# A change to a kernel

A Trainium2 kernel in raw Bass. Each change is traced through the code before it is run; then its result is given, and at the end why.

## The inputs

From the reference program:

~~~python
D_MODEL = 2048
BATCH = 1
SEQ = 256
DEPTH = 2
N_MEM = 256
EPS = 1e-6
SC_WIDTH = 1024
SC_KERNEL = 3
SSD_HEADS = 32
SSD_HEAD_DIM = 64
SSD_WIDTH = SSD_HEADS * SSD_HEAD_DIM
SSD_STATE = 128
SSD_GROUPS = 4
SSD_CONV = 4
SSD_CHUNK = 128
SSD_CONV_DIM = SSD_WIDTH + 2 * SSD_GROUPS * SSD_STATE
DT_MIN = 0.001
DT_MAX = 0.1
MLA_HEADS = 16
MLA_Q_RANK = 768
MLA_KV_RANK = 512
MLA_NOPE = 128
MLA_ROPE = 64
MLA_V = 128
MLA_WIDTH = MLA_HEADS * MLA_V
ROPE_THETA = 10000.0
Q_BLOCK = 128
MEM_HEADS = 4
MEM_HEAD_DIM = 128
MEM_WIDTH = MEM_HEADS * MEM_HEAD_DIM
EVEN_SPLITS = (SC_WIDTH, SC_WIDTH, SC_WIDTH, SC_WIDTH,
               SSD_WIDTH, SSD_CONV_DIM, SSD_HEADS, MEM_WIDTH, MEM_WIDTH)
EVEN_IN = sum(EVEN_SPLITS)
EVEN_OUT = SC_WIDTH + SSD_WIDTH + MEM_WIDTH
ODD_SPLITS = (MLA_Q_RANK, MLA_KV_RANK, MLA_ROPE, MLA_WIDTH, MEM_WIDTH, MEM_WIDTH)
ODD_IN = sum(ODD_SPLITS)
ODD_OUT = MLA_WIDTH + MEM_WIDTH
DEPTH_2 = 1
CHUNK = 64
N_MIXERS = 4
D_FF = 4 * D_MODEL
LRU_C = 8.0
def setup_inputs(seed=0):
    out = dict(first_inputs(seed))
    for name, value in second_inputs(seed + 1).items():
        if name != "x":
            out[name + "_2"] = value
    return out
def setup_inputs(seed=0):
    import zlib
    import numpy as np
    out = dict(_drawn_inputs(seed))
    spreads = {}
    factors = {'mem_norm_w': 8.0,
     'ssd_conv_b': 4.463,
     'norm1_w': 4.374,
     'mla_q_norm_w': 8.0,
     'mla_kv_norm_w': 6.811,
     'norm2_2': 3.304,
     'final_norm_2': 2.883,
     'ret_gn_gain_2': 5.112}
    for name, (base, spread) in spreads.items():
        noise = np.random.default_rng([zlib.crc32(name.encode()), seed]).standard_normal(out[name].shape)
        drawn = base * np.exp(spread * noise) if base else spread * noise
        out[name] = __import__('jax').numpy.asarray(drawn.astype(out[name].dtype))
    for name, factor in factors.items():
        out[name] = (out[name] * factor).astype(out[name].dtype)
    return out
~~~

## The kernel

This version passes the check below. Parts that the changes do not touch are left out, as marked.

~~~python
from contextlib import ExitStack
import numpy as np
import concourse.bass as bass
from concourse import mybir
P = 128
T = 256
D = 2048
EPS = 1e-6
AHEAD = 2
HALF = 8
F32 = mybir.dt.float32
F32R = mybir.dt.float32r
# ... lines 13 to 42 left out
VEC = {}
# ... lines 44 to 48 left out
    VEC[_name] = (_at, _at + _n)
    _at += _n
NVEC = _at
CONST = {}
# ... lines 53 to 57 left out
class Count:
    def __init__(self, first, per=0, i=0):
        self.first, self.per, self.i = first, per, i
    def __call__(self, j, lead=0):
        return self.i * self.per + (self.first + j + lead)
    def slot(self, j, n):
        assert self.per % n == 0
        return (self.first + j) % n
    def half(self, j, h, lead=0):
        return self.i * (2 * self.per) + (2 * (self.first + j) + h + 1 + lead)
    def filled(self, j):
        assert self.per % 4 == 0
        return self.i * (self.per * 4) + 16 * ((self.first + j) // 4 + 1)
def build(nc, streams, w_dt, vecs, consts, mla_mask, ret_tab, ret_decay, pos, x, mem, out):
    ctx = ExitStack()
    with ctx:
# ... lines 74 to 77 left out
        NB = 2
# ... lines 79 to 81 left out
        hs = sb("hs", [P, 16, 2, T], F32R)
        ys = sb("ys", [P, 20, 2, T], F32R)
        lat = sb("lat", [P, 10, 2, T], F32R)
        xT = sb("xT", [P, 16, T])
        kv = sb("kv", [P, 2048])
# ... lines 87 to 89 left out
        vec = sb("vec", [P, NVEC])
        con = sb("con", [P, NCONST])
        GEN = 4610
        gen = sb("gen", [P, GEN])
        pj = ctx.enter_context(nc.psum_tensor("pj", [P, 2, 512], F32))
        mx = ctx.enter_context(nc.psum_tensor("mx", [P, 6, 512], F32))
        kv_spill = nc.dram_tensor("kv_spill", [2, P, 2048], F32).ap()
        x_spill = nc.dram_tensor("x_spill", [P, 16 * T], F32).ap()
        ident, ones, upto, after = (con[:, CONST[n][0]:CONST[n][1]] for n in ("ident", "ones", "upto", "after"))
        keys = kv[:, 0:1024].rearrange("p (n t) -> p n t", n=4)
        values = kv[:, 1024:2048].rearrange("p (m c) -> p m c", m=2)
        xflat = xT[:].rearrange("p a b -> p (a b)")
        def V(name, k=0):
            a = VEC[name][0] + k
            return vec[:, a:a + 1]
# ... lines 105 to 145 left out
        evacuated = sem("evacuated")
        names = """mem_rows x_rows tables mem_squares mem_var mem_rsqrt mem_scaled x_squares x_var x_rsqrt x_scaled
            transposed part_hi part_taken v_rows v_rows_taken kv_spilled kv_free kv_loaded gate_tanh
            y_gate dt_logits dt_exp_in dt_exp dt_ready dte_logits dte_ready x_tile x_square
            x_spilled x_loaded acc_ready stat_ready var_ready rsqrt_ready h_hi h_ready conv_begun
            conv_done conv_tanh bc_ready cb_ready cb_taken brow_ready seg_rhs seg_ready decay_ready
# ... lines 152 to 158 stand in the diff
            fin_scale fin_rows fin_act fin_dve out_done""".split()
        S = {n: sem(n) for n in names}
        block = ctx.enter_context(nc.Block())
        total_panels = p0
        def run(engine, name, body, first=0):
            n = PHASES[name][1]
            last = n - 1 if name == ORDER[-1] else n
            if last - first == 1:
                body(first)
            else:
                with engine.Fori(first, last) as i:
                    body(i)
            if last < n:
                body(last)
        NORM = {"ssd": 0, "b_latent": 4, "kv": 5, "q": 6, "b_final": 7, "b_ret": 8, "ret_a": 9, "ret_b": 13, "b_mlp": 17,
# ... lines 174 to 208 left out
        cosT, sinT, krA, krB, latr = carve(0, [256, 256, 256, 256, 2560])
        lraw = latr.rearrange("p (a t) -> p a t", a=10)
        lnv, lny, lnt, lrstd = carve(3584, [256] * 4)
        mq_m, mz_m, mt_m, vh_m, p_m, pt_m = carve(GEN, [512, 512, 512, 512, 1024, 1024])
        lsq = xflat[:, 0:2560].rearrange("p (a t) -> p a t", a=10)
        norm_q = lnv, lny, lnt, lrstd
        norm_kv = [xflat[:, 2560 + 256 * k:2816 + 256 * k] for k in range(4)]
        rope_t = xflat[:, 3584:3840]
        qn_, kn_, vt_, vrow_, zz_, zt_, qr, qro = carve(1024, [512] * 6 + [256] + [256])
        mask, s_, pt_ = carve(GEN + 2048, [384, 768, 768])
        qn, kn, vtm = ([w[:, 0:256], w[:, 256:512]] for w in (qn_, kn_, vt_))
# ... lines 220 to 256 left out
        def _(pool):
            pool.nop().then_inc(S["kv_free"], 1)
            def spill(i):
                pool.wait_ge(S["v_rows_taken"], i * 4 + 4)
                pool.dma_start(kv_spill[i], kv[:]).then_inc(S["kv_spilled"], 16)
                pool.wait_ge(S["kv_spilled"], i * 16 + 16)
                pool.nop().then_inc(S["kv_free"], 1)
            run(pool, "mem", spill)
# ... lines 265 to 270 left out
            pool.wait_ge(S["y_ssd"], 16)
            pool.dma_start(xflat[:, 2048:], x_spill[:, 2048:]).then_inc(S["x_loaded"], 16)
            pool.wait_ge(S["y_mem"], 4)
            pool.dma_start(kv[:], kv_spill[0]).then_inc(S["kv_loaded"], 16)
            pool.dma_start(pos_i, pos).then_inc(S["pos_loaded"], 16)
# ... lines 276 to 281 stand in the diff
            pool.wait_ge(S["x_loaded"], 48)
            def mla_body(i):
                pool.wait_ge(evacuated, outputs("mla", i)(2, 1 + NB))
                for h in range(4):
                    a, b = 32 * h, 32 * (h ^ 1)
                    ins = nc.gpsimd.tensor_tensor(qro[a:a + 32], qr[b:b + 32], sinT[b:b + 32], ALU.mult)
                ins.then_inc(S["rope_turned"], 1)
            run(pool, "mla", mla_body)
# ... lines 290 to 300 left out
        def _(act):
            A = nc.scalar.activation
            def split(name, i, j, h):
                it = part(name, i, j, h)
                if it:
                    c, p, s, a, b = it
                    act.wait_ge(loaded[c.slot(p, 4)], c.filled(p))
                    if h == 0 or (name in ("out0", "out1") and j % 2 == 0):
                        act.wait_ge(half_started, c.half(p - 2, h, 1))
                    A(w_hi[:, s, 0:b - a, :], raw[:, c.slot(p, 4), a:b, :], ACT.Copy).then_inc(hi_ready, 1)
            def copy_half(name, i, o, weight=1):
                c = outputs(name, i)
                act.wait_ge(output_ready, c(o, 1))
                A(half[:, c.slot(o, NB)], pj[:, c.slot(o, NB), 0:T], ACT.Copy).then_inc(half_copied, weight)
            def rsqrt(k, v, y, weight=1):
                nc.scalar.preload_act_table_set(LOG_EXP)
                act.wait_ge(S["var_ready"], k)
                A(y, v, ACT.Ln)
                act.drain()
                A(y, y, ACT.Exp, scale=-0.5).then_inc(S["rsqrt_ready"], weight)
            act.dma_start(vec[:], vecs).then_inc(S["tables"], 16)
# ... lines 322 to 327 left out
            def row_rsqrt(k, var, rsqrt_):
# ... lines 329 to 332 left out
                A(rs4[:, 2 * k:2 * k + 2], rs4[:, 2 * k:2 * k + 2], ACT.Exp, scale=-0.5).then_inc(S[rsqrt_], 1)
            def hi_columns(g, dst, w):
                act.wait_ge(S["transposed"], g + 1)
                for u in range(2):
                    c = 2 * (g % 8) + u
                    A(dst[:, c, 0], mx[:, g % 6, T * u:T * (u + 1)], ACT.Copy, scale=V(w, c)).then_inc(S["part_hi"], 1)
# ... lines 339 to 343 left out
            for s in range(4):
                act.wait_ge(loaded[s // 2], 16)
                A(w_hi[:, s], raw[:, s // 2, HALF * (s % 2):HALF * (s % 2) + HALF], ACT.Copy).then_inc(hi_ready, 1)
# ... lines 347 to 367 left out
            def value_rows(i, n):
                act.wait_ge(S["v_rows"], i * 4 + n + 1)
                A(values[:, :, 128 * n:128 * n + 128], mx[:, n, 0:256].rearrange("p (m c) -> p m c", m=2),
                  ACT.Copy).then_inc(S["v_rows_taken"], 1)
# ... lines 372 to 395 left out
            def residual(name, ppo):
                gains, column_gain = NEXT.get(name, ([], None))
                def body(i):
                    for j in range(len(PHASES[name][0])):
# ... lines 400 to 404 left out
                        if j % ppo == ppo - 1:
# ... lines 406 to 411 left out
                            if column_gain:
                                A(hs[:, i * 4 + o, 0], xT[:, i * 4 + o], ACT.Copy,
                                  scale=dyn(column_gain, i, o)).then_inc(S["h_hi"], 1)
# ... lines 415 to 425 left out
            def ssd_body(i):
                O = outputs("ssd", i)
                M = Count(0, 1, i)
                for j in range(12):
                    if 2 <= j <= 7:
                        w = VEC["ssd_conv"][0] + 5 * (j - 2)
                        act.wait_ge(evacuated, O(j - 1, 1 + NB))
                        A(th[j % 2], cp[j % 2][:, 0:256], ACT.Identity, scale=vec[:, bass.ds(i * 30 + w, 1)],
                          bias=vec[:, bass.ds(i * 30 + (w + 4), 1)]).then_inc(S["conv_begun"], 1)
# ... lines 435 to 440 left out
                    if j == 5:
                        act.wait_ge(S["mem_pt"], M(0, 1))
                        A(pt_s, mx[:, 4], ACT.Copy).then_inc(S["mem_pt_copied"], 1)
                    if j == 5:
                        act.wait_ge(S["cb_ready"], i * 1 + 1)
                        A(brow, mx[:, 0, 256:384], ACT.Copy).then_inc(S["brow_ready"], 1)
# ... lines 447 to 449 left out
                    if j >= 8:
                        act.wait_ge(evacuated, O(j - 1, 1 + NB))
                        A(sz[:, j - 8], cp[j % 2][:, 3:259], ACT.Tanh, scale=0.5).then_inc(S["z_tanh"], 1)
                    if j == 10:
                        act.wait_ge(S["state_ready"], i * 1 + 1)
                        A(state, mx[:, 5], ACT.Copy).then_inc(S["state_copied"], 1)
# ... lines 456 to 461 left out
                    if 2 <= j <= 7:
                        act.wait_ge(S["conv_done"], i * 6 + (j - 1))
                        A(th[j % 2], cv[j % 2], ACT.Tanh).then_inc(S["conv_tanh"], 1)
# ... lines 465 to 467 left out
                    if j == 11:
                        nc.scalar.preload_act_table_set(EXP_TANH)
                        act.wait_ge(evacuated, O(11, 1 + NB))
                        A(th0, cv0, ACT.Tanh, scale=0.5).then_inc(S["mz_tanh"], 1)
                    split("ssd", i, j, 1)
                for n in range(4):
                    act.wait_ge(S["ssd_y"], i * 4 + n + 1)
                    A(ys[:, i * 4 + 4 + n, 0], xs[:, n], ACT.Copy).then_inc(S["y_ssd_hi"], 1)
# ... lines 476 to 478 left out
            def latent_body(i):
                for j in range(4):
                    split("latent", i, j, 0)
                    if i == 0 and j == 0:
                        rsqrt(NORM["b_latent"] + 1, nv, ny)
# ... lines 484 to 487 left out
            act.wait_ge(S["angle_ready"], 1)
            A(sinT, ang, ACT.Sin)
            A(cosT, ang, ACT.Sin, scale=0.5)
            act.drain().then_inc(S["sin_ready"], 1)
            for j in range(3):
                if j == 2:
                    act.wait_ge(S["x_spilled"], 32)
                    act.wait_ge(S["latent_ready"], 1)
                    A(lsq, lraw, ACT.Square).then_inc(S["latent_squares"], 1)
# ... lines 497 to 528 stand in the diff
                                k = 2 * u + q
                                e = s_[:, 384 * u + a:384 * u + b]
# ... lines 531 to 544 stand in the diff
                        split("mla", i, j, 0)
                    elif j == 7:
                        copy_half("mla", i, 8, 2)
                    else:
                        copy_half("mla", i, j if j < 3 else j + 1)
                    split("mla", i, j, 1)
                act.wait_ge(evacuated, O(8, 2 + NB))
                A(zt_, zz_, ACT.Tanh, scale=0.5).then_inc(S["mla_tanh"], 1)
            run(act, "mla", mla_body)
            residual("out1", 2)
            def ret_body(name, first):
                def body(i, opening=False):
                    O = outputs(name, i)
                    for j in range(12):
# ... lines 559 to 566 left out
                        if j == 10:
# ... lines 568 to 570 left out
                            A(kv[:, 0:1024], o_psum, ACT.Copy).then_inc(S["ret_o"], 1)
                        if j >= 9:
                            n = j - 9
                            act.wait_ge(evacuated, O(j - 1, 1 + NB))
                            A(th_r[:, T * (n % 2):T * (n % 2) + T], sg_r[:, n], ACT.Tanh,
                              scale=0.5).then_inc(S["ret_tanh"], 1)
# ... lines 577 to 583 left out
                    act.wait_ge(evacuated, O(11, 1 + NB))
                    A(th_r[:, T:2 * T], sg_r[:, 3], ACT.Tanh, scale=0.5).then_inc(S["ret_tanh"], 1)
# ... lines 586 to 605 left out
            for g in range(1, 8, 2):
                act.wait_ge(S["fin_rows"], g + 1)
                A(rows[:, g // 4, 512 * (g % 4):512 * (g % 4) + 512], fin_bank(g), ACT.Copy,
                  scale=rstd[:, 256 + g // 4:257 + g // 4]).then_inc(S["fin_act"], 1)
        @block.vector
        def _(dve):
            v = nc.vector
            TT, TS, STT = v.tensor_tensor, v.tensor_scalar, v.scalar_tensor_tensor
            def split(name, i, j, h):
                it = part(name, i, j, h)
                if it:
                    c, p, s, a, b = it
                    dve.wait_ge(hi_ready, c.half(p, h))
                    TT(w_lo[:, s, 0:b - a, :], raw[:, c.slot(p, 4), a:b, :], w_hi[:, s, 0:b - a, :].bitcast(F32),
                       ALU.subtract).then_inc(split_ready, 1)
# ... lines 621 to 631 left out
            def hi_lo(dst, src):
                dve.drain()
                v.tensor_copy(dst[0], src)
                dve.drain()
                return TT(dst[1], src, dst[0].bitcast(F32), ALU.subtract)
            def newton(vv, y, t, out_, s=1.0):
                TT(t, y, y, ALU.mult)
                dve.drain()
                TT(t, t, vv, ALU.mult)
                dve.drain()
                TS(t, t, -0.5, 1.5, ALU.mult, ALU.add)
                dve.drain()
                ins = TT(out_, y, t, ALU.mult)
                dve.drain()
                return ins
            def variance(k, bank, n, vv, a=0, b=T):
                dve.wait_ge(S["stat_ready"], k)
                TS(vv, mx[:, bank, a:b], 1.0 / n, EPS, ALU.mult, ALU.add).then_inc(S["var_ready"], 1)
# ... lines 650 to 773 left out
            def residual(name, ppo, opp=1, x_all=None):
# ... lines 775 to 779 left out
                def body(i):
                    def column(gain, o):
                        return vec[:, bass.ds(i * 4 + (VEC[gain][0] + o), 1)]
                    for j in range(len(PHASES[name][0])):
# ... lines 784 to 796 left out
                        if j % ppo == ppo - 1 and gains:
# ... lines 798 to 800 left out
                            if column_gain:
                                dve.wait_ge(S["h_hi"], i * 4 + (SQ[name] + o + 1))
                                STT(out=hs[:, i * 4 + o, 1], in0=xT[:, i * 4 + o], scalar=column(column_gain, o),
                                    in1=hs[:, i * 4 + o, 0].bitcast(F32), op0=ALU.mult,
                                    op1=ALU.subtract).then_inc(S["h_ready"], 1)
# ... lines 806 to 812 left out
            def softmax_shift(M, heads, scores):
                for u in range(heads):
                    dve.wait_ge(S["mem_scores"], M(u, 1))
                    v.reduce_max(mstat[:, 4 * u:4 * u + 2], scores(u).rearrange("p (q k) -> p q k", q=2), AX.X)
# ... lines 817 to 819 left out
            def softmax_scale(M, heads, probs):
                for u in range(heads):
                    dve.wait_ge(S["mem_probs"], M(u, 1))
                    v.reciprocal(mstat[:, 4 * u + 2:4 * u + 4], mstat[:, 4 * u + 2:4 * u + 4])
                    dve.drain()
                    for q in range(2):
# ... lines 826 to 841 stand in the diff
            def ssd_body(i):
                w0 = VEC["ssd_conv"][0]
                M = Count(0, 1, i)
                xdt_v = [w.rearrange("p (h d) -> p h d", h=8) for w in xdt]
                nrm = [em[k // 2][:, 256 * (k % 2):256 * (k % 2) + 256] for k in range(4)]
                def conv(n):
                    src, t3, t2 = cp[n % 2], cv[n % 2], th[n % 2]
                    def w(k):
                        return vec[:, bass.ds(i * 30 + (w0 + 5 * n + k), 1)]
                    dve.wait_ge(S["conv_begun"], i * 6 + (n + 1))
                    STT(out=t3, in0=src[:, 1:257], scalar=w(1), in1=t2, op0=ALU.mult, op1=ALU.add)
                    dve.drain()
                    STT(out=t2, in0=src[:, 2:258], scalar=w(2), in1=t3, op0=ALU.mult, op1=ALU.add)
# ... lines 855 to 857 left out
                def silu(n):
                    dve.wait_ge(S["conv_tanh"], i * 6 + (n + 1))
                    dst = (bT, cT, xs[:, 0], xs[:, 1], xs[:, 2], xs[:, 3])[n]
# ... lines 861 to 880 left out
                for j in range(12):
# ... lines 882 to 891 left out
                    if j == 5:
                        dve.wait_ge(S["seg_ready"], i * 4 + 3)
                        TT(r0.rearrange("p (h d) -> p h d", h=8),
                           da[:, 1, bass.ds(i * 8, 8)].unsqueeze(2).to_broadcast([P, 8, 64]),
                           ones[:, 0:64].unsqueeze(1).to_broadcast([P, 8, 64]), ALU.mult).then_inc(S["eq_lhs"], 1)
# ... lines 897 to 901 left out
                    if j == 6:
                        dve.wait_ge(S["mem_pv"], M(0, 1))
# ... lines 904 to 952 left out
                dve.wait_ge(S["rsqrt_ready"], i * 1 + 1)
                newton(*nrm)
                dve.wait_ge(S["mz_tanh"], i * 1 + 1)
# ... lines 956 to 958 left out
                hi_lo((ys[:, i, 0], ys[:, i, 1]), cv1).then_inc(S["y_mem"], 1)
# ... lines 960 to 964 left out
                for n in range(4):
                    dve.wait_ge(S["y_ssd_hi"], i * 4 + n + 1)
                    TT(ys[:, i * 4 + 4 + n, 1], xs[:, n], ys[:, i * 4 + 4 + n, 0].bitcast(F32),
                       ALU.subtract).then_inc(S["y_ssd"], 1)
# ... lines 969 to 993 left out
            for cc in (c1, c2, c3):
                dve.drain()
                STT(out=ang, in0=kk_, scalar=-cc, in1=ang, op0=ALU.mult, op1=ALU.add)
            dve.drain()
            pi = float(np.nextafter(np.float32(np.pi), np.float32(0)))
            TS(ang, ang, pi, -pi, ALU.min, ALU.max).then_inc(S["angle_ready"], 1)
            dve.wait_ge(S["sin_ready"], 1)
            TT(cosT, cosT, cosT, ALU.mult)
            TS(sinT, sinT, V("sin_sign"), None, ALU.mult)
            dve.drain()
            TS(cosT, cosT, -2.0, 1.0, ALU.mult, ALU.add)
            dve.drain()
            for j in range(3):
# ... lines 1007 to 1063 stand in the diff
                        pm = pstat[:, 0:4].rearrange("p (u q) -> p u q", u=2)
                        v.reduce_max(pm[:, :, 0], s3[:, :, 0:128], AX.X)
# ... lines 1066 to 1071 stand in the diff
                        dve.drain()
                        for u in range(2):
                            for q, a, b in ((0, 0, 128), (1, 128, 384)):
                                k = 8 + 2 * u + q
# ... lines 1076 to 1083 stand in the diff
                        split("mla", i, j, 0)
                        dve.wait_ge(S["rope_turned"], i * 1 + 1)
                        TT(qr, qr, cosT, ALU.mult)
                        dve.drain()
                        TT(qr, qr, qro, ALU.add)
                        dve.drain().then_inc(S["qk_ready"], 1)
                    elif j == 7:
                        evac("mla", i, 8, zz_[:, 256:512], 2, scale=rstd[:, 0:T])
                    else:
                        evac("mla", i, j if j < 3 else j + 1,
# ... lines 1094 to 1099 stand in the diff
                dve.wait_ge(S["mla_pv"], i * 1 + 1)
# ... lines 1101 to 1107 stand in the diff
                dve.wait_ge(S["stat_ready"], NORM["b_ret"] + 1)
                TS(nv2[:, 258:516], mx[:, 0, 0:258], 1.0 / D, EPS, ALU.mult, ALU.add)
                TS(nt2[:, 0:258], mx[:, 0, 0:258], EPS / D, EPS * EPS, ALU.mult, ALU.add)
                dve.drain()
                STT(out=nv2[:, 0:258], in0=mx[:, 1, 0:258], scalar=1.0 / D, in1=nt2[:, 0:258], op0=ALU.mult,
                    op1=ALU.add)
                dve.drain().then_inc(S["var_ready"], 2)
            def ret_inverse():
                dve.wait_ge(S["rsqrt_ready"], NORM["b_ret"] + 1)
# ... lines 1117 to 1128 left out
            def ret_body(name, first):
                def body(i, opening=False):
# ... lines 1131 to 1148 left out
                    def gated(a, b):
                        dve.drain()
                        STT(out=o_r[:, a:b], in0=o_r[:, a:b], scalar=0.5, in1=sg_r[:, a:b], op0=ALU.mult, op1=ALU.mult)
                        yy = ys[:, bass.ds(i * 4 + a, b - a)]
# ... lines 1153 to 1157 left out
                    for j in range(12):
# ... lines 1159 to 1190 left out
                        dst = (rq[:, 0:256], rq[:, 256:512], rq[:, 0:256], rq[:, 256:512],
# ... lines 1192 to 1210 left out
            for b in range(FF_BLOCKS):
                def up_body(i, opening=False):
                    for j in range(4):
# ... lines 1214 to 1227 left out
                        yy = ys[:, i * 4 + j]
# ... lines 1229 to 1240 left out
        def _(pe):
            mm = nc.tensor.matmul
            def panel(name, i, j, pieces, before={}, mid={}, late=()):
                c, O = panels(name, i), outputs(name, i)
# ... lines 1245 to 1273 left out
            def tiles(src, a, b):
                return [src[:, k] for k in range(a, b)]
            def whole(name, i, j, src, before={}, mid={}):
                panel(name, i, j, [(j, tiles(src, 0, 16), 0, True, True, 1)], before, mid)
            def transpose_to(dst, src):
                return nc.tensor.transpose(dst, src, ident)
# ... lines 1280 to 1293 left out
            def mem_body(i):
                O = outputs("mem", i)
                def value_rows(n):
                    pe.wait_ge(evacuated, O(4 + n, 1 + NB))
                    for m in range(2):
                        ins = transpose_to(mx[:, n, 128 * m:128 * m + 128], vt[n % 2][:, 128 * m:128 * m + 128])
                    ins.then_inc(S["v_rows"], 1)
# ... lines 1301 to 1349 left out
            def two_panels(name, src, cut_, wait):
                c, O = panels(name, 0), outputs(name, 0)
# ... lines 1352 to 1381 left out
            def mem_scores(q_, key_, bank):
                for q in range(2):
                    ins = mm(mx[:, bank, T * q:T * q + T], q_[:, 128 * q:128 * q + 128], key_, start=True, stop=True)
                ins.then_inc(S["mem_scores"], 1)
            def mem_pt(probs, bank):
                for k in range(2):
                    for q in range(2):
                        ins = transpose_to(mx[:, bank, T * k + 128 * q:T * k + 128 * q + 128],
                                           probs[:, T * q + 128 * k:T * q + 128 * k + 128])
                ins.then_inc(S["mem_pt"], 1)
            def mem_pv(vh, pt, bank):
# ... lines 1393 to 1396 left out
            def ssd_body(i):
                O = outputs("ssd", i)
                M = Count(0, 1, i)
                def seg(r):
# ... lines 1401 to 1403 left out
                    mm(mx[:, 1 + r % 2], after, rr[r % 2], start=True, stop=True).then_inc(S["seg_ready"], 1)
# ... lines 1405 to 1418 left out
                def stat():
                    pe.wait_ge(S["ssd_summed"], i * 1 + 1)
                    mm(mx[:, 5, 0:T], ones, ssq[:, 0], start=True, stop=True).then_inc(S["stat_ready"], 1)
                for j in range(12):
# ... lines 1423 to 1427 left out
                    if j == 1:
                        pe.wait_ge(evacuated, O(0, 1 + NB))
                        mem_scores(mq_s, keys[:, i], 3)
                    if j == 5:
                        pe.wait_ge(S["mem_pt_copied"], M(0, 1))
                        mem_pv(vh_s, pt_s, 3)
                    if j == 4:
# ... lines 1435 to 1439 left out
                        pe.wait_ge(S["mem_scaled_probs"], M(0, 1))
# ... lines 1441 to 1456 left out
                    if j == 9:
# ... lines 1458 to 1460 left out
                        mm(mx[:, 5], brow, xdte, start=True, stop=True).then_inc(S["state_ready"], 1)
            run(pe, "ssd", ssd_body)
            pe.wait_ge(S["y_ssd"], 12)
            residual("out0", 2, ys, {3: (S["y_mem"], 4)} | {16 + n: (S["y_ssd"], 13 + n) for n in range(4)}, late=(3,))
            def latent_body(i):
                for j in range(4):
                    if i == 0 and j == 0:
                        whole("latent", i, j, hs, {15: (S["h_ready"], 16)}, {11: lambda: square_sum(1)})
                    else:
                        whole("latent", i, j, hs)
            pe.wait_ge(S["h_ready"], 15)
            latent_body(0)
# ... lines 1473 to 1531 stand in the diff
                    mm(mx[:, 5, T * u:T * u + T], vrow_[:, T * u:T * u + 128], pt_[:, 384 * u:384 * u + 256],
                       start=True, stop=False)
                    ins = mm(mx[:, 5, T * u + 128:T * u + 256], vrow_[:, T * u + 128:T * u + 256],
                             pt_[:, 384 * u + 256:384 * u + 384], start=False, stop=True)
                ins.then_inc(S["mla_pv"], 1)
            pe.wait_ge(S["lat_ready"], 7)
            pe.wait_ge(S["krope_ready"], 1)
            run(pe, "mla", mla_body)
            pe.wait_ge(S["y_mla"], 7)
            residual("out1", 2, ys, {18: (S["y_mla"], 8)})
            def ret_body(name, first):
                def body(i, opening=False):
                    O = outputs(name, i)
                    for j in range(12):
# ... lines 1546 to 1549 left out
                        if 5 <= j <= 8:
                            n = j - 5
                            pe.wait_ge(evacuated, O(4 + n, 1 + NB))
# ... lines 1553 to 1565 left out
                        if j == 9:
                            pe.wait_ge(S["ret_vcent"], i * 1 + (first + 1))
                            pe.wait_ge(S["decay_used"], i * 1 + (first + 1))
                            for n in range(4):
                                dst = mx[:, 3 + n // 2, T * (n % 2):T * (n % 2) + T]
# ... lines 1571 to 1574 left out
                        if j == 10:
# ... lines 1576 to 1578 left out
                            ins.then_inc(S["stat_ready"], 1)
# ... lines 1580 to 1613 left out
def _stream(name, inp):
# ... lines 1615 to 1620 left out
    for i in range(n):
# ... lines 1622 to 1642 left out
        elif name == "mla":
            uq, ukv = inp["mla_w_uq"], inp["mla_w_ukv"]
            qc, kc = 384 * i, 512 * i
            qr = np.concatenate([uq[:, qc + 128:qc + 192], uq[:, qc + 320:qc + 384]], axis=1)
# ... lines 1647 to 1733 left out
~~~

## The check

Each version is built for the chip and then run in the instruction-level simulator with its race detector on. The run must end, and the outputs must be finite and agree with the reference within bounds. A version can fail by a data race, a semaphore race, a deadlock, NaN or inf, wrong values, a read of memory that it has not written, or a refusal by the build. The simulator fills memory that was never written with NaN and refuses most reads of bytes that still belong to an earlier tile. The race detector takes semaphore waits and drains, with what follows from them, as order. Queue order serves between TensorE's matmuls and transposes, except in the row-tile case below; on another engine it does not order a compute instruction's write after an earlier compute instruction's read, whatever the distance. It also counts as data races, when nothing orders them, two engines on one PSUM bank and 32-partition quadrant, reads included; two matmuls from different row tiles of one tiling mode into one bank and quadrant; and two Pool instructions in which different Q7 cores both read or both write the same 16 partitions, the cores being counted from each operand's start partition. A wait on an engine's compute instruction covers its earlier compute instructions. Most reads of SBUF or PSUM bytes last written under another tensor's name are refused, padding included.

## Change 1, to the kernel above

~~~diff
--- before.py
+++ after.py
@@ -152,7 +152,7 @@
             mix_ready ydiag_ready xs_ready xs_rows xdt_ready state_ready state_copied yoff_ready
             eq_lhs eq_logits eq_ready z_tanh mz_tanh ssd_gated ssd_squares ssd_summed ssd_y y_ssd_hi y_ssd mem_scores
             mem_shift mem_probs mem_scaled_probs mem_pt mem_pt_copied mem_pv y_mem pos_loaded
-            angle_ready sin_ready mask_loaded latent_ready latent_squares lat_ready krope_ready
+            angle_ready sin_ready mask_loaded latent_ready latent_squares latent_sums krope_in krope_ready lat_scaled lat_hi lat_ready
             rope_turned qk_ready mla_vt mla_vrow mla_scores mla_shift mla_probs mla_probs_scaled
             mla_pt mla_pt_copied mla_pv mla_tanh y_mla ret_tab_loaded decay_loaded decay_used ret_qk
             ret_vt ret_vrow ret_scores ret_pv ret_o ret_vcent ret_squares ret_tanh y_ret y_up
@@ -276,6 +276,19 @@
             pool.wait_ge(S["h_ready"], 16)
             pool.dma_start(x_spill, xflat).then_inc(S["x_spilled"], 16)
             pool.wait_ge(S["x_spilled"], 32)
+            pool.wait_ge(S["krope_in"], 1)
+            for h in range(4):
+                a, b = 32 * h, 32 * (h ^ 1)
+                nc.gpsimd.tensor_tensor(rope_t[a:a + 32], krA[b:b + 32], sinT[b:b + 32], ALU.mult)
+            pool.drain()
+            nc.gpsimd.tensor_tensor(krA, krA, cosT, ALU.mult)
+            pool.drain()
+            nc.gpsimd.tensor_tensor(krA, krA, rope_t, ALU.add)
+            nc.gpsimd.memset(krB[0:64], 0.0)
+            pool.drain()
+            nc.gpsimd.tensor_copy(krB[64:128], krA[64:128])
+            pool.drain()
+            nc.gpsimd.memset(krA[64:128], 0.0).then_inc(S["krope_ready"], 1)
             pool.wait_ge(S["y_mem"], 8)
             pool.dma_start(mask, mla_mask).then_inc(S["mask_loaded"], 16)
             pool.dma_start(xflat[:, 0:2048], x_spill[:, 0:2048]).then_inc(S["x_loaded"], 16)
@@ -497,32 +510,48 @@
                 split("latent_tail", 0, j, 0)
                 copy_half("latent_tail", 0, j)
                 split("latent_tail", 0, j, 1)
-            rsqrt(NORM["kv"] + 1, *norm_kv[0:2])
-            rsqrt(NORM["q"] + 1, *norm_q[0:2])
+            def latent_high(k, c, n=1):
+                act.wait_ge(S["lat_scaled"], k)
+                A(lat[:, c:c + n, 0], lraw[:, c:c + n], ACT.Copy).then_inc(S["lat_hi"], 1)
             def memq_body(i):
                 O = outputs("memq", i)
                 M = Count(4, 2, i)
                 for j in range(4):
-                    if j == 3:
+                    split("memq", i, j, 0)
+                    if i == 0 and j == 0:
+                        rsqrt(NORM["kv"] + 1, *norm_kv[0:2])
+                        rsqrt(NORM["q"] + 1, *norm_q[0:2])
+                    if i == 0 and j == 1:
+                        latent_high(1, 4)
+                    if j == 2:
                         mem_exp(M, 2, lambda u: mx[:, u], [p_m[:, 0:512], p_m[:, 512:1024]],
                                 [vh_m[:, 0:256], vh_m[:, 256:512]],
                                 lambda u: values[:, :, bass.ds(i * 256 + 128 * u, 128)])
-                    split("memq", i, j, 0)
+                    if j == 3:
+                        for u in range(2):
+                            act.wait_ge(S["mem_pt"], M(u, 1))
+                            A(pt_m[:, 512 * u:512 * u + 512], mx[:, 2 + u], ACT.Copy).then_inc(S["mem_pt_copied"], 1)
                     copy_half("memq", i, j)
-                    if j < 3:
-                        split("memq", i, j, 1)
-                act.wait_ge(evacuated, O(3, 1 + NB))
-                A(mt_m, mz_m, ACT.Tanh, scale=0.5).then_inc(S["mz_tanh"], 1)
-                for u in range(2):
-                    act.wait_ge(S["mem_pt"], M(u, 1))
-                    A(pt_m[:, 512 * u:512 * u + 512], mx[:, 2 + u], ACT.Copy).then_inc(S["mem_pt_copied"], 1)
-                split("memq", i, 3, 1)
+                    if j == 3:
+                        act.wait_ge(evacuated, O(3, 1 + NB))
+                        A(mt_m, mz_m, ACT.Tanh, scale=0.5).then_inc(S["mz_tanh"], 1)
+                    split("memq", i, j, 1)
+                    if i == 0 and j == 2:
+                        latent_high(2, 5)
+                        latent_high(3, 6)
+                    if i == 0 and j == 3:
+                        latent_high(4, 7)
+                    if i == 1 and j == 0:
+                        latent_high(5, 8)
+                        latent_high(6, 9)
+                    if i == 1 and j == 2:
+                        latent_high(7, 0, 4)
             act.wait_ge(S["kv_loaded"], 16)
-            run(act, "memq", memq_body)
+            memq_body(0)
+            memq_body(1)
             def mla_body(i):
                 O = outputs("mla", i)
-                for j in range(8):
-                    if j == 6:
+                def exps():
                         act.wait_ge(S["mla_shift"], i * 1 + 1)
                         for u in range(2):
                             for q, a, b in ((0, 0, 128), (1, 128, 384)):
@@ -531,14 +560,17 @@
                                 A(e, e, ACT.Exp, scale=MLA_SCALE, bias=pstat[:, k:k + 1],
                                   accum_out=pstat[:, 4 + k:5 + k])
                         act.drain().then_inc(S["mla_probs"], 1)
+                for j in range(8):
+                    if j != 3:
+                        split("mla", i, j, 0)
+                    if j == 6:
+                        exps()
                     if j == 7:
                         act.wait_ge(S["mla_vt"], i * 1 + 1)
                         A(vrow_, mx[:, 2], ACT.Copy).then_inc(S["mla_vrow"], 1)
                         act.wait_ge(S["mla_pt"], i * 1 + 1)
                         A(pt_.rearrange("p (u c) -> p u c", u=2), mx[:, 3:5, 0:384],
                           ACT.Copy).then_inc(S["mla_pt_copied"], 1)
-                    if j != 3:
-                        split("mla", i, j, 0)
                     if j == 3:
                         copy_half("mla", i, 3)
                         copy_half("mla", i, 4)
@@ -826,16 +858,6 @@
                         ins = TS(probs[u][:, T * q:T * q + T], probs[u][:, T * q:T * q + T],
                                  mstat[:, 4 * u + 2 + q:4 * u + 3 + q], None, ALU.mult)
                     ins.then_inc(S["mem_scaled_probs"], 1)
-            def rope(dst, tmp):
-                for h in range(4):
-                    a, b = 32 * h, 32 * (h ^ 1)
-                    TT(tmp[a:a + 32], dst[b:b + 32], sinT[b:b + 32], ALU.mult)
-                dve.drain()
-                TT(dst, dst, cosT, ALU.mult)
-                dve.drain()
-                ins = TT(dst, dst, tmp, ALU.add)
-                dve.drain()
-                return ins
             dve.drain()
             v.memset(cp0[:, 0:3], 0.0)
             v.memset(cp1[:, 0:3], 0.0)
@@ -1007,57 +1029,83 @@
                 if j == 2:
                     dve.drain().then_inc(S["latent_ready"], 1)
                 split("latent_tail", 0, j, 0)
+                if j == 2:
+                    dve.wait_ge(S["latent_squares"], 1)
+                    TT(lsq[:, 0:2], lsq[:, 0:2], lsq[:, 2:4], ALU.add)
+                    TT(lsq[:, 4:7], lsq[:, 4:7], lsq[:, 7:10], ALU.add)
+                    dve.drain()
+                    TT(lsq[:, 0], lsq[:, 0], lsq[:, 1], ALU.add)
+                    TT(lsq[:, 4], lsq[:, 4], lsq[:, 5], ALU.add)
+                    dve.drain()
+                    TT(lsq[:, 4], lsq[:, 4], lsq[:, 6], ALU.add).then_inc(S["latent_sums"], 1)
                 evac("latent_tail", 0, j, lraw[:, 8 + j] if j < 2 else krA, scale=rstd[:, 0:T])
                 split("latent_tail", 0, j, 1)
-            variance(NORM["kv"] + 1, 0, 512, norm_kv[0])
-            variance(NORM["q"] + 1, 1, 768, norm_q[0])
-            dve.drain()
-            rope(krA, rope_t)
-            v.tensor_copy(krB[64:128], krA[64:128])
-            v.memset(krB[0:64], 0.0)
-            dve.drain()
-            v.memset(krA[64:128], 0.0).then_inc(S["krope_ready"], 1)
-            dve.wait_ge(S["rsqrt_ready"], NORM["kv"] + 1)
-            newton(*norm_kv)
-            for c in range(4):
-                STT(out=lraw[:, c], in0=lraw[:, c], scalar=V("kv_norm", c), in1=norm_kv[3], op0=ALU.mult,
-                    op1=ALU.mult)
-            hi_lo((lat[:, 0:4, 0], lat[:, 0:4, 1]), lraw[:, 0:4]).then_inc(S["lat_ready"], 1)
-            dve.wait_ge(S["rsqrt_ready"], NORM["q"] + 1)
-            newton(*norm_q)
-            def normalise_q(c):
-                STT(out=lraw[:, c], in0=lraw[:, c], scalar=vec[:, bass.ds(c + VEC["kv_norm"][0], 1)],
-                    in1=lrstd, op0=ALU.mult, op1=ALU.mult)
-                yy = lat[:, c]
-                hi_lo((yy[:, 0], yy[:, 1]), lraw[:, c]).then_inc(S["lat_ready"], 1)
+            dve.drain().then_inc(S["krope_in"], 1)
+            def scale_latent(c, w, rstd_):
+                k = c - 4 if w == "q_norm" else c
+                return STT(out=lraw[:, c], in0=lraw[:, c], scalar=V(w, k), in1=rstd_, op0=ALU.mult, op1=ALU.mult)
+            def low_latent(k, c, n=1):
+                dve.wait_ge(S["lat_hi"], k)
+                TT(lat[:, c:c + n, 1], lraw[:, c:c + n], lat[:, c:c + n, 0].bitcast(F32),
+                   ALU.subtract).then_inc(S["lat_ready"], 1)
+            def memq_gate(i):
+                dve.wait_ge(S["mz_tanh"], i * 1 + 5)
+                STT(out=mz_m, in0=mt_m, scalar=1.0, in1=mz_m, op0=ALU.add, op1=ALU.mult)
+                dve.drain()
+                dve.wait_ge(S["mem_pv"], Count(4, 2, i)(1, 1))
+                STT(out=mt_m.rearrange("p (u t) -> p u t", u=2), in0=mx[:, 4:6, 0:256], scalar=0.5,
+                    in1=mz_m.rearrange("p (u t) -> p u t", u=2), op0=ALU.mult, op1=ALU.mult)
+                yy = ys[:, 2 * i:2 * i + 2]
+                hi_lo((yy[:, :, 0], yy[:, :, 1]), mt_m.rearrange("p (u t) -> p u t", u=2)).then_inc(S["y_mem"], 2)
             def memq_body(i):
                 M = Count(4, 2, i)
                 for j in range(4):
-                    if j < 3:
-                        normalise_q(i * 3 + (4 + j))
-                    if j == 3:
+                    if j == 2:
                         softmax_shift(M, 2, lambda u: mx[:, u])
+                    split("memq", i, j, 0)
+                    if i == 0 and j == 0:
+                        variance(NORM["kv"] + 1, 0, 512, norm_kv[0])
+                        variance(NORM["q"] + 1, 1, 768, norm_q[0])
+                    if j == 2:
                         softmax_scale(M, 2, [p_m[:, 0:512], p_m[:, 512:1024]])
-                    split("memq", i, j, 0)
+                    if i == 0 and j == 3:
+                        low_latent(2, 5)
+                        low_latent(3, 6)
+                        scale_latent(7, "q_norm", lrstd).then_inc(S["lat_scaled"], 1)
+                    if i == 1 and j == 0:
+                        low_latent(4, 7)
+                    if i == 1 and j == 1:
+                        low_latent(5, 8)
+                        low_latent(6, 9)
+                    if i == 1 and j == 3:
+                        low_latent(7, 0, 4)
                     evac("memq", i, j, (mq_m, mz_m)[j // 2][:, T * (j % 2):T * (j % 2) + T], scale=rstd[:, 0:T])
-                    if j < 3:
-                        split("memq", i, j, 1)
-                dve.wait_ge(S["mz_tanh"], i * 1 + 5)
-                STT(out=mz_m, in0=mt_m, scalar=1.0, in1=mz_m, op0=ALU.add, op1=ALU.mult)
-                dve.drain()
-                dve.wait_ge(S["mem_pv"], M(1, 1))
-                STT(out=mt_m.rearrange("p (u t) -> p u t", u=2), in0=mx[:, 4:6, 0:256], scalar=0.5,
-                    in1=mz_m.rearrange("p (u t) -> p u t", u=2), op0=ALU.mult, op1=ALU.mult)
-                yy = ys[:, bass.ds(i * 2, 2)]
-                hi_lo((yy[:, :, 0], yy[:, :, 1]), mt_m.rearrange("p (u t) -> p u t", u=2)
-                      ).then_inc(S["y_mem"], 2)
-                split("memq", i, 3, 1)
-            run(dve, "memq", memq_body)
-            dve.wait_ge(S["mask_loaded"], 16)
+                    split("memq", i, j, 1)
+                    if i == 0 and j == 0:
+                        dve.wait_ge(S["rsqrt_ready"], NORM["q"] + 1)
+                        newton(*norm_q)
+                        newton(*norm_kv[0:3], lnv)
+                        scale_latent(4, "q_norm", lrstd).then_inc(S["lat_scaled"], 1)
+                    if i == 0 and j == 1:
+                        for c in (5, 6):
+                            scale_latent(c, "q_norm", lrstd).then_inc(S["lat_scaled"], 1)
+                        low_latent(1, 4)
+                    if i == 1 and j == 0:
+                        for c in (8, 9):
+                            scale_latent(c, "q_norm", lrstd).then_inc(S["lat_scaled"], 1)
+                    if i == 1 and j == 1:
+                        for c in range(4):
+                            ins = scale_latent(c, "kv_norm", lnv)
+                        ins.then_inc(S["lat_scaled"], 1)
+                if i == 0:
+                    memq_gate(0)
+            memq_body(0)
+            memq_body(1)
             s3 = s_.rearrange("p (u c) -> p u c", u=2)
-            def mla_body(i):
+            def mla_body(i, opening=False):
                 for j in range(8):
-                    if j == 5:
+                    if j == 6:
+                        dve.wait_ge(S["mask_loaded"], 16)
                         dve.wait_ge(S["mla_scores"], i * 1 + 1)
                         TT(s3, mx[:, 0:2, 0:384], mask.unsqueeze(1).to_broadcast([P, 2, 384]), ALU.add)
                         dve.drain()
@@ -1066,6 +1114,8 @@
                         v.reduce_max(pm[:, :, 1], s3[:, :, 128:384], AX.X)
                         dve.drain()
                         TS(pstat[:, 0:4], pstat[:, 0:4], -MLA_SCALE, None, ALU.mult).then_inc(S["mla_shift"], 1)
+                    if j != 3:
+                        split("mla", i, j, 0)
                     if j == 6:
                         dve.wait_ge(S["mla_probs"], i * 1 + 1)
                         v.reciprocal(pstat[:, 8:12], pstat[:, 4:8])
@@ -1076,8 +1126,6 @@
                                 e = s_[:, 384 * u + a:384 * u + b]
                                 ins = TS(e, e, pstat[:, k:k + 1], None, ALU.mult)
                         ins.then_inc(S["mla_probs_scaled"], 1)
-                    if j != 3:
-                        split("mla", i, j, 0)
                     if j == 3:
                         evac("mla", i, 3, kn[0])
                         evac("mla", i, 4, kn[1])
@@ -1094,6 +1142,8 @@
                              (qn[0], qn[1], qr, None, vtm[0], vtm[1], zz_[:, 0:256])[j],
                              scale=rstd[:, 0:T] if j == 6 else None)
                     split("mla", i, j, 1)
+                    if opening and j == 2:
+                        memq_gate(1)
                 dve.wait_ge(S["mla_tanh"], i * 1 + 1)
                 STT(out=zz_, in0=zt_, scalar=1.0, in1=zz_, op0=ALU.add, op1=ALU.mult)
                 dve.drain()
@@ -1101,7 +1151,8 @@
                 STT(out=zt_, in0=mx[:, 5], scalar=0.5, in1=zz_, op0=ALU.mult, op1=ALU.mult)
                 yy = ys[:, bass.ds(i * 2 + 4, 2)]
                 hi_lo((yy[:, :, 0], yy[:, :, 1]), zt_.rearrange("p (u t) -> p u t", u=2)).then_inc(S["y_mla"], 1)
-            run(dve, "mla", mla_body)
+            mla_body(0, True)
+            run(dve, "mla", mla_body, 1)
             dve.wait_ge(S["x_loaded"], 48)
             residual("out1", 2, x_all=64)
             def ret_variance():
@@ -1473,59 +1524,62 @@
             latent_body(1)
             for j in range(3):
                 whole("latent_tail", 0, j, hs)
-            pe.wait_ge(S["latent_squares"], 1)
-            for k, (a, b) in enumerate(((0, 4), (4, 10))):
-                for c in range(a, b):
-                    ins = mm(mx[:, k, 0:T], ones, lsq[:, c], start=c == a, stop=c == b - 1)
-                ins.then_inc(S["stat_ready"], 1)
+            def latent_stats():
+                pe.wait_ge(S["latent_sums"], 1)
+                for k, c in ((0, 0), (1, 4)):
+                    mm(mx[:, k, 0:T], ones, lsq[:, c], start=True, stop=True).then_inc(S["stat_ready"], 1)
             def memq_body(i):
                 O = outputs("memq", i)
                 M = Count(4, 2, i)
+                def scores():
+                    pe.wait_ge(evacuated, O(1, 1 + NB))
+                    for u in range(2):
+                        mem_scores(mq_m[:, T * u:T * u + T], keys[:, i * 2 + u], u)
+                def probs():
+                    for u in range(2):
+                        pe.wait_ge(S["mem_scaled_probs"], M(u, 1))
+                        mem_pt(p_m[:, 512 * u:512 * u + 512], 2 + u)
                 for j in range(4):
-                    whole("memq", i, j, hs)
-                    if j == 2:
-                        pe.wait_ge(evacuated, O(1, 1 + NB))
-                        for u in range(2):
-                            mem_scores(mq_m[:, T * u:T * u + T], keys[:, i * 2 + u], u)
-                for u in range(2):
-                    pe.wait_ge(S["mem_scaled_probs"], M(u, 1))
-                    mem_pt(p_m[:, 512 * u:512 * u + 512], 2 + u)
+                    whole("memq", i, j, hs,
+                          mid={8: latent_stats} if i == 0 and j == 0 else {5: scores} if j == 2 else
+                          {10: probs} if j == 3 else {})
                 for u in range(2):
                     pe.wait_ge(S["mem_pt_copied"], M(u, 1))
                     mem_pv(vh_m[:, T * u:T * u + T], pt_m[:, 512 * u:512 * u + 512], 4 + u)
             pe.wait_ge(S["kv_loaded"], 16)
-            run(pe, "memq", memq_body)
+            memq_body(0)
+            memq_body(1)
             def mla_body(i):
                 O = outputs("mla", i)
                 kv_t, q_t = tiles(lat, 0, 4), tiles(lat, 4, 10)
+                def scores():
+                    pe.wait_ge(S["qk_ready"], i * 1 + 1)
+                    for u, kr_ in enumerate((krA, krB)):
+                        for q, a, n in ((0, 0, 128), (1, 128, 256)):
+                            dst = mx[:, u, a:a + n]
+                            mm(dst, qn[u][:, 128 * q:128 * q + 128], kn[u][:, 0:n], start=True, stop=False)
+                            ins = mm(dst, qr[:, 128 * q:128 * q + 128], kr_[:, 0:n], start=False, stop=True)
+                    ins.then_inc(S["mla_scores"], 1)
+                def value_rows():
+                    pe.wait_ge(evacuated, O(6, 1 + NB))
+                    for u in range(2):
+                        for k in range(2):
+                            ins = transpose_to(mx[:, 2, T * u + 128 * k:T * u + 128 * k + 128],
+                                               vtm[u][:, 128 * k:128 * k + 128])
+                    ins.then_inc(S["mla_vt"], 1)
+                def probs():
+                    pe.wait_ge(S["mla_probs_scaled"], i * 1 + 1)
+                    for u in range(2):
+                        for a in (0, 128, 256):
+                            ins = transpose_to(mx[:, 3 + u, a:a + 128], s_[:, 384 * u + a:384 * u + a + 128])
+                    ins.then_inc(S["mla_pt"], 1)
                 for j in range(8):
                     panel("mla", i, j, (
                         [(0, q_t, 0, True, True, 1)], [(1, q_t, 0, True, True, 1)], [(2, q_t, 0, True, True, 1)],
                         [(3, kv_t, 0, True, True, 1), (4, kv_t, 4, True, True, 1)],
                         [(5, kv_t, 0, True, True, 1)], [(6, kv_t, 0, True, True, 1)],
-                        [(7, tiles(hs, 0, 16), 0, True, True, 1)], [(8, tiles(hs, 0, 16), 0, True, True, 2)])[j])
-                    if j == 4:
-                        pe.wait_ge(S["qk_ready"], i * 1 + 1)
-                        for u, kr_ in enumerate((krA, krB)):
-                            for q, a, n in ((0, 0, 128), (1, 128, 256)):
-                                dst = mx[:, u, a:a + n]
-                                mm(dst, qn[u][:, 128 * q:128 * q + 128], kn[u][:, 0:n], start=True, stop=False)
-                                ins = mm(dst, qr[:, 128 * q:128 * q + 128], kr_[:, 0:n], start=False, stop=True)
-                        ins.then_inc(S["mla_scores"], 1)
-                    if j in (5, 6):
-                        u = j - 5
-                        pe.wait_ge(evacuated, O(5 + u, 1 + NB))
-                        for k in range(2):
-                            ins = transpose_to(mx[:, 2, T * u + 128 * k:T * u + 128 * k + 128],
-                                               vtm[u][:, 128 * k:128 * k + 128])
-                        if u == 1:
-                            ins.then_inc(S["mla_vt"], 1)
-                    if j == 6:
-                        pe.wait_ge(S["mla_probs_scaled"], i * 1 + 1)
-                        for u in range(2):
-                            for a in (0, 128, 256):
-                                ins = transpose_to(mx[:, 3 + u, a:a + 128], s_[:, 384 * u + a:384 * u + a + 128])
-                        ins.then_inc(S["mla_pt"], 1)
+                        [(7, tiles(hs, 0, 16), 0, True, True, 1)], [(8, tiles(hs, 0, 16), 0, True, True, 2)])[j],
+                        mid={2: scores, 10: value_rows} if j == 6 else {9: probs} if j == 7 else {})
                 pe.wait_ge(S["mla_vrow"], i * 1 + 1)
                 pe.wait_ge(S["mla_pt_copied"], i * 1 + 1)
                 for u in range(2):
~~~

### Trace

1. Hunks in order.
 - Names: adds `latent_sums`, `krope_in`, `lat_scaled`, `lat_hi`.
 - Pool: rope on `krA`, `krB` and `rope_t` moves here, `krope_in` to `krope_ready`.
 - ACT: norm rsqrts go inside memq, `latent_high` is added, memq is unrolled, and the softmax pieces and mla `exps` shift place.
 - DVE: `rope` is removed, the squares are pre-summed in `lsq`, memq carries scale and low parts, `memq_gate(1)` lands in mla trip 0 after j=2, and mla scores are handled at j=6.
 - PE: stats, scores and transposes become `mid` callbacks on mx banks 0 to 4.

2. Pool rope, Q7 cores. Each of the four 32-partition multiplies uses cores 0 and 1, on disjoint blocks (h=0 reads `krA[32:64]`, h=1 reads `krA[0:32]`). The full-height `krA*cosT` would have core 2 reading what core 0 read, but `pool.drain()` stands between. The add and `memset(krB[0:64])` write different buffers with the same cores on partitions 0 to 63. The copy at 64 to 127 counts cores 0 to 3 where the add used 4 to 7; a drain separates them, and another precedes `memset(krA[64:128])`. The Trainium skill's GPSIMD page says consecutive Pool instructions are no barrier; every dependent pair here has a drain. All operands are fp32 in SBUF, so no PSUM rule applies.

3. Who fills and frees these bytes? `krA` is evacuated at latent_tail j=2, then `dve.drain().then_inc(S["krope_in"], 1)`. `sinT` and `cosT` were finished earlier on DVE. `rope_t` is xflat 3584:3840, and `x_spilled` 32 is waited first. It is disjoint from `lsq` (0:2560) and `norm_kv` (2560:3584). PE still waits `krope_ready` 1 before mla.

4. Do the pre-sums keep the values? 0:2 += 2:4 and 4:7 += 7:10, drain, 0 += 1 and 4 += 5, drain, 4 += 6. Chunk 0 holds four squares and chunk 4 holds 4 to 9, six. That matches divisors 512 and 768. The last add carries `latent_sums`. DVE waits `latent_squares` after `latent_ready`; ACT does the squares before its own split there, so no cycle forms.

5. Stats at memq trip 0, j=0, tile 8 write banks 0 and 1. DVE waits for them after split 0 and before evac 0; ACT does its rsqrts after split 0 and before copy_half 0. PE needs neither to finish panel 0. Scores overwrite banks 0 and 1 at j=2 after `evacuated, O(1, 1 + NB)`, and evac 1 follows both variances. DVE waits `rsqrt_ready` for q, which covers kv and ACT's read of `lnv`; `newton(*norm_kv[0:3], lnv)` may then reuse `lnv` after the drain in the q newton.

6. Counts of `lat_scaled`: 1 is c4 (trip 0, j0), 2 and 3 are c5, c6 (j1), 4 is c7 (j3), 5 and 6 are c8, c9 (trip 1, j0), 7 is c0..3 (trip 1, j1). ACT consumes 1 at j1, 2 and 3 after j2, 4 after j3, 5 and 6 after trip 1 j0, 7 after j2. DVE takes low parts 1 at j1, 2 and 3 at j3, 4 at trip 1 j0, 5 and 6 at j1, 7 at j3. Each wait is met by an earlier item on the other queue. `lat_ready` ends at 7, as PE waits. The gain index is c for kv and c-4 for q, equal to the old offset c from `kv_norm`.

7. Could memq deadlock? ACT `split` at j=2, h=0 waits `c.half(p - 2, h, 1)`. If p is j+2 by `AHEAD`, that is the second half of panel 2, whose tile 5 scores need only evac 1. DVE's `softmax_shift` before its split needs the same scores. At j=3, `probs` at tile 10 waits `mem_scaled_probs`, issued at DVE j=2 after ACT `mem_exp`. ACT's split 0 at j=3 needs only the half start at tile 8, then `mem_pt`. ACT keeps `copy_half` before split 1, so the unwaited h=1 split still follows `output_ready`. The inside of `panel` is left out.

8. `memq_gate(0)` waits `mz_tanh` 5 and `mem_pv` 6. Both come without DVE: ACT's tanh needs evac 3, already issued. On trip 1, banks 4 and 5 are rewritten after `mem_pt_copied`, which chains back through `mem_scaled_probs` to DVE work later than the gate. `mz_m` is rewritten by DVE evac after `hi_lo`'s drains. ACT rewrites `mt_m` only after `evacuated` of trip 1 output 3, later than the gate's reads.

9. `memq_gate(1)` waits `mz_tanh` 6 and `mem_pv` 8 (2+4+1+1), neither of which needs PE's mla. Meanwhile mla evacs 0 to 2 write `qn` (gen 1024:1536) and `qr` (4096:4352), not `mz_m` or `mt_m`. Does `qn` overwrite `lraw` while `low_latent(7,0,4)` reads it? Evac 0 waits on PE, which waited `lat_ready` 7, so it is ordered.

10. Is the mask load circular? Pool waits `y_mem` 8 (4+2+2), reached at mla j=2, then loads, waits `x_loaded` 48, and turns rope. DVE first needs `rope_turned` at j=3, after the gate. `mask`, `s_` and `pt_` overlay `p_m` and `pt_m`; `y_mem` 8 follows `mem_pv` 8, which covers PE's earlier reads. DVE waits `mask_loaded` before using it.

11. Mla j=6: scores at tile 2 wait `qk_ready` from j=3. DVE shifts, splits, then waits `mla_probs`; ACT splits, then runs `exps`. `value_rows` waits output 6, evacuated at j=5, which covers output 5. At j=7, probs at tile 9 wait `mla_probs_scaled` from DVE j=6; ACT's split needs the tile 8 half start. Next trip, bank 2 follows `mla_vrow`, banks 3 and 4 follow `mla_pt_copied`, `s_` follows `mla_pv`, and bank 5 chains through `mla_probs_scaled`. `mx` bank 4 is rewritten long after gate 1 read it.

12. DVE runs trip 0 apart, `run(dve, "mla", mla_body, 1)` the rest; `Count` values follow i unchanged. A hidden caller of `rope` cannot be checked.

13. No fault stands. The riskiest new access is Pool's core-shifted rope, closed by its `pool.drain()` lines; next is the late `memq_gate(1)`, closed by `y_mem` 8 before the mask DMA. The forecast is a pass, with the remaining doubt on unseen `panel` placement.

Verdict before the run: it passes the check (chance of passing: 82 in 100).

### Result

The version failed with a data race.

~~~text
RaceCondition: Single-core race (core 0)
WRITE(xT) without proper synchronization with prior op READ(xT) which is Pool instruction #19, but this WRITE is only synchronized with Pool instructions through #4.
Prior Instruction I-1258 :  PL TensorTensor out=[dt.float32@gen_set+512:[[4610, 128], [1, 256]]] in=[dt.float32@gen_set+512:[[4610, 128], [1, 256]], dt.float32@xT_set+3584:[[4096, 128], [1, 256]]] op=AluOpType.add 
Current Instruction I-2376 : ACT Activation wait:S[mem_pt]>=6 out=[dt.float32@xT_set+3584:[[4096, 128], [1, 512]]] in=[dt.float32@mx_set+1536:[[3072, 128], [1, 512]], 0, 1, 0] func=ActivationFunctionType.Copy  update:S[mem_pt_copied]++1
~~~

## Trying a fix

The message pairs Pool's #19, the add into `krA` that reads `rope_t` at xT 3584:3840, with ACT's later write of xT 3584:4096. `carve(GEN, ...)` puts `pt_m` at xflat 3072:4096, so the write is `pt_m[:, 512:1024]`; `mem_pt` 6 is `M(1, 1)` = 4+0+1+1, memq trip 0, j=3. The order through Pool #4 is older than the rope. In the kernel before the change DVE did the rope ahead of memq, in the chain that ACT followed; `nc.gpsimd.tensor_tensor(krA, krA, rope_t, ALU.add)` moved it to Pool, whose `krope_ready` only PE awaits, before mla. ACT has to know that Pool is done with `rope_t`. A wait on `krope_ready` ahead of the j=3 copies supplies it late, only where the bytes are reused. It also covers trip 1 and mla's `pt_` at 3200:3968, both written by ACT later.

~~~diff
--- before.py
+++ after.py
@@ -529,4 +529,5 @@
                                 lambda u: values[:, :, bass.ds(i * 256 + 128 * u, 128)])
                     if j == 3:
+                        act.wait_ge(S["krope_ready"], 1)
                         for u in range(2):
                             act.wait_ge(S["mem_pt"], M(u, 1))
~~~

`krope_ready` sits on Pool's last rope instruction, after drains, so the wait covers #19 and the writes of `rope_t`. It is raised once, so the repeated wait for 1 stays met. Pool needs only `x_spilled` 32 and `krope_in` 1 there, both reached before memq without this ACT copy, so no cycle forms. The remaining risk is a second race in the later memq or mla steps that this one hid. Chance of passing: 80 in 100.

The patched version passed the check.

The run confirms that waiting on `krope_ready` before ACT's j=3 copies clears the reported race and that no second fault shows; the patched version was not run on a chip. The patch cures the fault. It orders a little more than the race needs: the u=0 copy, which does not touch `rope_t`, also waits, and the wait lasts through Pool's closing copy and memsets. That `carve(GEN, ...)` lays its pieces out from xflat 0 rests on the left-out body of `carve`; the message itself gives the written columns, xT 3584:4096.

## Why change 1 failed

Reads before an overwrite by another engine need semaphore order; the rule comes from the message and the check. Before the change the chain through `mem_scaled_probs`, the transposes and `mem_pt` covered the read, because DVE ran the rope, with drains, before its memq work.

The Trainium skill's overview says engines synchronise only through semaphores, so a chip could get a corrupted `krA`, or stray `rope_t` writes in `pt_m`, if Pool is late (not run).

The trace in hindsight. Step 3 went wrong. It called `rope_t` "disjoint from `lsq` (0:2560) and `norm_kv` (2560:3584)" and stopped there, assuming that no other name used those columns while Pool now runs beside memq. Step 13 repeated this by closing Pool's new rope with its `pool.drain()` lines, which order Pool only against itself.

Step 10 had placed `mask`, `s_` and `pt_` over `p_m` and `pt_m`, but never compared them with `rope_t`. Summing the sizes in the `carve(GEN, ...)` line would have shown the overlap. `gen` is exactly GEN wide, so that carve lies past it, and the reload of `xflat[:, 0:2048]` after `S["y_mem"], 8` points to xT. Listing the waits on `krope_ready` would then have shown that none came before the memq trips. No step listed what the removal of DVE's `rope` took away.

The counts in steps 5, 6, 8 and 9 agree with the printed lines.

To carry over. When work moves to another engine, compare its scratch with every later use of the same bytes, under whatever name. Check that each conflicting access by another engine is ordered after the new engine's last use, through its completion semaphore or a chain of waits that covers it, since the old engine's queue position may have been the only link.
